# A change to a kernel

A Trainium2 kernel in Tile. Each change is traced through the code before it is run; then its result is given, and at the end why.

## The inputs

From the reference program:

~~~python
D_MODEL = 1024
BATCH = 1
SEQ = 256
DEPTH = 1
CHUNK = 64
CONV_DIM = D_MODEL
CONV_WIDTH = 31
GLA_HEADS = 4
GLA_DK = D_MODEL // 2
GLA_DV = D_MODEL
GLA_HK = GLA_DK // GLA_HEADS
GLA_HV = GLA_DV // GLA_HEADS
GATE_RANK = 16
GATE_TAU = 16.0
N_GROUPS = 8
EXPERTS_PER_GROUP = 8
N_EXPERTS = N_GROUPS * EXPERTS_PER_GROUP
TOP_K = 2
D_EXPERT = D_MODEL // 2
MOE_BLOCK = 128
LN_EPS = 1e-5
RMS_EPS = 1e-6
DEEPNORM_ALPHA = (2.0 * DEPTH) ** 0.25
DEEPNORM_BETA = (8.0 * DEPTH) ** -0.25
IN_SPLITS = (CONV_DIM, CONV_DIM, GLA_DK, GLA_DK, GLA_DV, GLA_DV, GATE_RANK, D_MODEL, D_MODEL)
D_IN_PROJ = sum(IN_SPLITS)
PLE_DIM = 256
EPS = 1e-6
LRU_WIDTH = 1024
LRU_BLOCKS = 8
LRU_BLOCK = LRU_WIDTH // LRU_BLOCKS
LRU_CONV = 4
LRU_C = 8.0
N_HEADS = 8
HEAD_DIM = 128
N_KV_HEADS = 2
GROUP = N_HEADS // N_KV_HEADS
ATTN_WIDTH = N_HEADS * HEAD_DIM
KV_WIDTH = N_KV_HEADS * HEAD_DIM
IDX_HEADS = 8
IDX_DIM = 64
TOPK_MAX = 256
Q_BLOCK = 128
N_BUCKETS = 32
MAX_DISTANCE = 128
D_FF = 3072
def setup_inputs(seed=0):
    out = dict(first_inputs(seed))
    for name, value in second_inputs(seed + 1).items():
        if name != "x":
            out[name + "_2"] = value
    return out
def setup_inputs(seed=0):
    import zlib
    import numpy as np
    out = dict(_drawn_inputs(seed))
    spreads = {}
    factors = {'b_in': 3.885,
     'conv_b': 3.681,
     'conv_ln_g': 2.86,
     'conv_ln_b': 5.34,
     'b_conv_out': 4.132,
     'b_gate_up': 3.554,
     'gla_norm_g': 3.708,
     'b_router_group': 6.873,
     'b_router_expert': 7.423,
     'lru_conv_b_2': 4.165,
     'lru_ba_2': 64.0,
     'lru_bx_2': 43.147,
     'q_norm_2': 8.0,
     'k_norm_2': 8.0,
     'ffn_conv_b_2': 8.0,
     'ple_norm_2': 7.568}
    for name, (base, spread) in spreads.items():
        noise = np.random.default_rng([zlib.crc32(name.encode()), seed]).standard_normal(out[name].shape)
        drawn = base * np.exp(spread * noise) if base else spread * noise
        out[name] = __import__('jax').numpy.asarray(drawn.astype(out[name].dtype))
    for name, factor in factors.items():
        out[name] = (out[name] * factor).astype(out[name].dtype)
    return out
~~~

## The kernel

This version passes the check below. Parts that the changes do not touch are left out, as marked.

~~~python
import math
from contextlib import ExitStack
import numpy as np
import concourse.bass as bass
import concourse.tile as tile
from concourse import mybir
F32 = mybir.dt.float32
F32R = mybir.dt.float32r
I32 = mybir.dt.int32
U32 = mybir.dt.uint32
AF = mybir.ActivationFunctionType
ALU = mybir.AluOpType
AX = mybir.AxisListType
PSUM = bass.MemoryType.PSUM
T = 256
D = 1024
P = 128
KC = D // P
NT = T // P
ALPHA = 2.0 ** 0.25
# ... lines 21 to 23 left out
N_EXP = 64
CAP = 32
N_BLK = 15
N_RING = (4, 1, 5)
# ... lines 28 to 40 left out
VEC = {}
ROW = {}
CON = {}
# ... lines 44 to 49 left out
NVEC = _pack(VEC, [
# ... lines 51 to 53 left out
    ("q_norm", 1), ("k_norm", 1), ("fconv_w", 72), ("fconv_b", 24), ("ln1_b", 8), ("ln1_g", 8), ("mix_norm", 8),
])
NROW = _pack(ROW, [
    ("b_k", 512), ("b_v", 1024), ("b_out", 1024),
    ("ln1_g", 1024), ("ln1_b", 1024), ("ln2_g", 1024), ("ln2_b", 1024),
    ("ffn_norm", 1024), ("ple_norm", 1024), ("b_rt", 72),
])
NCON = _pack(CON, [("ident", 128), ("sl", 128), ("su", 128), ("cind", 2), ("iota", 64), ("causal", 128), ("buck", 384)])
# ... lines 62 to 66 left out
def consts():
# ... lines 68 to 72 left out
    put("ident", np.eye(P))
# ... lines 74 to 85 left out
def layout(inp):
# ... lines 87 to 89 left out
    out["x"] = np.ascontiguousarray(x.reshape(NT, P, D).transpose(1, 0, 2)).reshape(P, NT * D)
    out["xT"] = np.ascontiguousarray(x.T.reshape(KC, P, T).transpose(1, 0, 2)).reshape(P, KC * T)
# ... lines 92 to 104 left out
    out["wsm"] = np.ascontiguousarray(wf.reshape(KC, P, -1).transpose(1, 0, 2)).reshape(P, -1)
# ... lines 106 to 111 left out
    wm = np.empty((N_EXP, 6, P, 2, 1024), np.float32)
    wm[:, 0:4, :, :, 0:512] = g["w1"][0].reshape(N_EXP, 4, 2, P, 512).transpose(0, 1, 3, 2, 4)
    wm[:, 0:4, :, :, 512:1024] = g["w3"][0].reshape(N_EXP, 4, 2, P, 512).transpose(0, 1, 3, 2, 4)
    wm[:, 4:6] = g["w2"][0].reshape(N_EXP, 4, P, 2, 512).transpose(0, 3, 2, 1, 4).reshape(N_EXP, 2, P, 2, 1024)
    out["wm"] = wm.reshape(N_EXP, 6, P, 2048)
# ... lines 117 to 127 left out
    out["wsm2"] = np.ascontiguousarray(w.reshape(KC, P, -1).transpose(1, 0, 2)).reshape(P, -1)
# ... lines 129 to 131 left out
    wp = g["w_ple_proj_2"][0].reshape(2, P, 2, 512).transpose(2, 1, 0, 3).reshape(2, P, D)
    out["wpp"] = np.ascontiguousarray(np.concatenate([wp, np.stack([pT, pT])], 2))
    out["rel"] = np.ascontiguousarray(g["rel_bias_2"])
    vec = {
# ... lines 136 to 141 left out
        "fconv_w": g["ffn_conv_w_2"][0], "fconv_b": g["ffn_conv_b_2"][0], "ln1_b": g["ln1_b"][0], "ln1_g": g["ln1_g"][0], "mix_norm": g["mix_norm_2"][0],
    }
    out["vec"] = np.ascontiguousarray(np.concatenate([_pcol(vec[n]) for n in VEC], 1))
    row = {
        "b_k": b1("k"), "b_v": b1("v"), "b_out": g["b_out"][0],
        "ln1_g": g["ln1_g"][0], "ln1_b": g["ln1_b"][0],
        "ln2_g": g["ln2_g"][0], "ln2_b": g["ln2_b"][0],
        "ffn_norm": g["ffn_norm_2"][0], "ple_norm": g["ple_norm_2"][0],
        "b_rt": np.concatenate([g["b_router_group"][0], g["b_router_expert"][0]]),
# ... lines 151 to 156 left out
class Builder:
    def __init__(self, tc, I, ctx):
        self.tc, self.nc, self.I = tc, tc.nc, I
# ... lines 160 to 162 left out
        self.after, self.ready, self.held = None, [], []
# ... lines 164 to 166 left out
        self.ring = pool(name="ring", bufs=N_RING[0])
        self.small = pool(name="small", bufs=2)
        self.psum = pool(name="psum", bufs=8, space=PSUM)
# ... lines 170 to 173 left out
        self.x1 = self.cpool.tile([P, NT, D], F32, tag="x1", name="x1")
        self.pa, self.pb = pool(name="pa", bufs=1), pool(name="pb", bufs=1)
        self.gain = self.cpool.tile([P, D], F32, tag="gain", name="gain")
    def nm(self, s):
        self.n += 1
        return f"{s}_{self.n}"
    def t(self, pool, shape, tag, dt=F32, bufs=None):
        kw = {} if bufs is None else {"bufs": bufs}
        return pool.tile(shape, dt, tag=tag, name=self.nm(tag), **kw)
    def ps(self):
        return self.t(self.psum, [P, 512], "ps")
    def v(self, name, i=0, n=1):
        o, _ = VEC[name]
        return self.vec[:, o + i:o + i + n]
    def c(self, name):
        o, n = CON[name]
        return self.con[:, o:o + n]
# ... lines 191 to 195 left out
    def spread_row(self, t, name):
        nc = self.nc
        o, w = ROW[name]
        nc.scalar.dma_start(t[0:1, :], self.I["row"][0:1, o:o + w])
        def part(c):
            ps = self.ps()
            nc.tensor.matmul(ps, self.ones[0:1, :], t[0:1, c:c + 512], start=True, stop=True)
            nc.scalar.copy(t[:, c:c + 512], ps)
        return [lambda c=c: part(c) for c in range(0, w, 512)]
    def load_gain(self, name):
        o, w = ROW[name]
        self.nc.sync.dma_start(self.gain, self.I["row"][0:1, o:o + w].to_broadcast([P, w]))
    def load(self, src, pool=None):
        w = self.t(pool or self.ring, [P, 2048], "w")
        self.nc.sync.dma_start(w, src)
        return w
    def next_w(self):
        self.wi += 1
        if self.ready:
            return self.ready.pop(0)
        return self.load(self.W[self.wi - 1])
    def pump(self, n=None):
        if n is None:
            while self.fg or self.bg:
                (self.fg or self.bg).pop(0)()
            return
        if self.fg:
            self.fg.pop(0)()
        for _ in range(min(n, len(self.bg))):
            self.bg.pop(0)()
    def split(self, src, shape, pool, tag="hl"):
# ... lines 227 to 230 left out
        late = lambda i: self.tc.issue_after(self.after[i].ins) if self.after is not None else ExitStack()
        for i in range(n):
            ks = slice(i * shape[1] // n, (i + 1) * shape[1] // n)
            with late(0):
                nc.scalar.copy(hi[:, ks], src[:, ks])
            with late(1):
                nc.vector.tensor_tensor(lo[:, ks], src[:, ks], hi[:, ks].bitcast(F32), ALU.subtract)
        self.pump(self.npump)
        return hi, lo
    def weights(self, k):
        v = lambda a: a.rearrange("p (k c) -> p k c", k=k)
        if self.held:
            hi, lo = self.held.pop(0)
            self.pump(self.npump)
            return v(hi), v(lo)
        return self.split(v(self.next_w()), [P, k, 2048 // k], self.hl)
# ... lines 247 to 254 left out
    def proj_T(self, n, xh, xl, evac, j0=0):
        nc = self.nc
        for j in range(j0, j0 + n):
            whole = self.wi in self.whole
            if not whole:
                hi, lo = self.weights(8)
# ... lines 261 to 282 left out
    def proj_tok(self, nk, xh, xl, evac, ahead=False):
        nc = self.nc
        pss = [self.ps() for _ in range(NT)]
        for kg in range(nk):
            hi, lo = self.weights(4)
# ... lines 288 to 302 left out
    def rpow(self, out, src, scale, eps):
        n = out.shape[-1]
        t = self.t(self.small, [P, n], "rp")
        self.nc.vector.tensor_scalar(t, src, scale, eps, ALU.mult, ALU.add)
# ... lines 307 to 323 left out
    def setup(self):
        nc, I = self.nc, self.I
# ... lines 326 to 328 left out
        self.xt = self.t(self.ring, [P, KC, T], "w")
        w = self.t(self.ring, [P, 2048], "w")
        for h in range(2):
            hs = slice(4 * h, 4 * h + 4)
            nc.sync.dma_start(self.xt[:, hs, :], I["xT"].rearrange("p (k t) -> p k t", k=KC)[:, hs, :])
            nc.sync.dma_start(w[:, h * 1024:(h + 1) * 1024], I["w1"][0][:, h * 1024:(h + 1) * 1024])
        self.ready += [w, self.load(I["w1"][1])]
        self.wsm = self.t(cp, [P, KC, 88], "wsm")
        self.rel = self.t(cp, [32, 8], "rel")
        nc.sync.dma_start(self.wsm, I["wsm"].rearrange("p (k c) -> p k c", k=KC))
# ... lines 339 to 341 left out
        o, n = ROW["b_rt"]
        self.b_rt = self.t(cp, [P, n], "b_rt")
        nc.sync.dma_start(self.b_rt[0:1, :], I["row"][0:1, o:o + n])
    def block1(self):
        nc, I, tc = self.nc, self.I, self.tc
        self.W, self.wi = I["w1"], 0
        ident = self.c("ident")
        with ExitStack() as es:
# ... lines 350 to 353 left out
            s = self.s1 = self.moe_ctx.enter_context(tc.tile_pool(name="s1", bufs=5))
            self.g8 = self.moe_ctx.enter_context(tc.tile_pool(name="g8", bufs=4))
# ... lines 356 to 359 left out
            def q4(shape):
                if not rest:
                    w = self.t(self.g8, [P, 2, 1024], "w")
                    rest.extend([w[:, 0, :], w[:, 1, :]])
                return rest.pop(0).rearrange("p (a b) -> p a b", a=shape[1])
# ... lines 365 to 367 left out
            xh, xl = s8([P, KC, T], F32R), s8([P, KC, T], F32R)
# ... lines 369 to 384 left out
            def dec0():
                ps = self.ps()
                for k in range(KC):
                    r = 32 * (k % 4)
                    nc.tensor.matmul(ps[r:r + 16, :T], self.wsm[:, k, 0:16], xtv[:, k, :], start=(k < 4), stop=(k >= 4),
                                     tile_position=(0, r), skip_group_check=True)
# ... lines 391 to 417 left out
            acc = self.t(self.pa, [P, 8, T], "w")
            cw = VEC["conv_w"][0]
            def tap(m, j):
                wj = self.vec[:, cw + m * CW + j:cw + m * CW + j + 1]
                d = CW - 1 - j
                a = acc[:, m, d:]
# ... lines 424 to 427 left out
            pa = {}
            def ev_g(j, o):
                sg = e2([P, 2, T])
                for i in range(2):
                    m = 2 * j + i
                    nc.scalar.activation(sg[:, i, :], o[:, i, :], AF.Sigmoid, bias=self.v("b_g", m))
                    nc.vector.scalar_tensor_tensor(u[:, m, :], pa[j][:, i, :], self.v("b_a", m), sg[:, i, :], ALU.add, ALU.mult)
                self.bg += [lambda m=m, k=k: tap(m, k) for k in reversed(range(CW)) for m in (2 * j, 2 * j + 1)]
            for i in range(4):
                self.proj_T(1, xh, xl, pa.__setitem__, i)
# ... lines 438 to 457 left out
            vt = self.x1
# ... lines 459 to 464 left out
            def state(t, hp):
                if hp == 0:
                    states.extend([q4([P, 4, 256]) for _ in range(2)])
                pss = [self.ps() for _ in range(2)]
# ... lines 469 to 500 left out
            def outT(t, hp):
# ... lines 502 to 506 left out
                for i in range(4):
                    nc.tensor.transpose(ps[:, i * P:(i + 1) * P], og[:, i * P:(i + 1) * P], ident)
                fs, ts = slice(4 * hp, 4 * hp + 4), slice(t * P, (t + 1) * P)
                y = e2([P, 4, P])
                nc.vector.tensor_tensor(y, ps.rearrange("p (i t) -> p i t", i=4), rT[:, fs, ts], ALU.mult)
                self.split_psum(oh[:, fs, ts], ol[:, fs, ts], y)
            st = lambda t, hp: (lambda: state(t, hp))
            ot = lambda t: [lambda: outT(t, 0), lambda: outT(t, 1)]
            self.fg += [st(0, 0), st(0, 1), nop, lambda: outs(0), st(1, 0), *ot(0), st(1, 1), nop, lambda: outs(1), nop, *ot(1)]
            def gate(b0):
                sg = [q4([P, 4, T]) for _ in range(2)]
                def ev(j, o):
                    for k in range(2):
                        b = b0 + 2 * j + k
                        nc.scalar.activation(sg[j // 2][:, 2 * (j % 2) + k, :], o[:, k, :], AF.Tanh, bias=hb[:, b:b + 1], scale=0.5)
                self.proj_T(4, xh, xl, ev)
                return sg
            self.early = [self.load(I["wm"][0, 0], s), self.load(I["wm"][0, 1], self.pb)]
            sgb = gate(8)
            sga = gate(0)
            while self.fg:
                self.fg.pop(0)()
            self.pump()
            zs = []
            self.conv_norm(acc, s8, q4, g4, zs)
            def ev_go(j, o):
                sv = sgb[j // 2][:, 2 * (j % 2):2 * (j % 2) + 2, :]
                nc.vector.scalar_tensor_tensor(sv, sv, 1.0, o, ALU.add, ALU.mult)
            self.proj_T(4, oh, ol, ev_go)
            self.pump()
            zh, zl = zs
            self.early += [self.load(I["wm"][0, 2 + j], p) for j, p in enumerate((s, s, self.g8))]
            mh, ml = self.t(late, [P, 8, T], "m", F32R), self.t(late, [P, 8, T], "m", F32R)
            def ev_c(j, o):
                sv = sga[j // 2][:, 2 * (j % 2):2 * (j % 2) + 2, :]
                js = slice(2 * j, 2 * j + 2)
                yc = e2([P, 2, T])
                for k in range(2):
                    nc.scalar.activation(yc[:, k, :], o[:, k, :], AF.Identity, bias=self.v("b_co", 2 * j + k))
                nc.vector.scalar_tensor_tensor(sv, sv, 1.0, yc, ALU.add, ALU.mult)
                nc.vector.tensor_tensor(sv, sv, sgb[j // 2][:, 2 * (j % 2):2 * (j % 2) + 2, :], ALU.add)
                nc.scalar.copy(mh[:, js, :], sv)
                nc.vector.tensor_tensor(ml[:, js, :], sv, mh[:, js, :].bitcast(F32), ALU.subtract)
            self.proj_T(4, zh, zl, ev_c)
            self.early.append(self.load(I["wm"][0, 5], self.pa))
            front.close()
            self.ring2 = self.moe_ctx.enter_context(tc.tile_pool(name="ring2", bufs=N_RING[1]))
            x1 = self.x1
            nc.sync.dma_start(x1, I["x"].rearrange("p (t d) -> p t d", t=NT))
# ... lines 556 to 561 stand in the diff
                xc = x1[:, t, c * 512:(c + 1) * 512]
                nc.vector.scalar_tensor_tensor(xc, o, 0.5, xc, ALU.mult, ALU.add)
                self.ln_stats(st, t, c, xc)
            def rbias0():
                ps = self.ps()
                for k in range(KC):
                    nc.tensor.matmul(ps[0:1, :72], self.v("ln1_b", k), self.wsm[:, k, 16:88], start=(k == 0), stop=False)
                nc.tensor.matmul(ps[0:1, :72], self.ones[0:1, 0:1], self.b_rt[0:1, :], start=False, stop=True)
                nc.scalar.copy(self.b_rt[0:1, :], ps[0:1, :72])
            def rbias1():
                ps = self.ps()
                nc.tensor.matmul(ps[:, :72], self.ones[0:1, :], self.b_rt[0:1, :], start=True, stop=True)
                nc.scalar.copy(self.b_rt, ps[:, :72])
            def rscale():
                wr = self.wsm[:, :, 16:88]
                nc.vector.tensor_tensor(wr, wr, self.v("ln1_g", 0, 8).rearrange("p (k o) -> p k o", o=1).to_broadcast([P, KC, 72]), ALU.mult)
            def rcenter():
                ps = self.ps()
                for k in range(KC):
                    nc.tensor.matmul(ps[:, :72], self.ones, self.wsm[:, k, 16:88], start=(k == 0), stop=(k == KC - 1))
                wr = self.wsm[:, :, 16:88]
                nc.vector.scalar_tensor_tensor(wr, ps[:, :72].rearrange("p (o n) -> p o n", o=1).to_broadcast([P, KC, 72]), -1.0 / D, wr,
                                               ALU.mult, ALU.add)
            pl = []
            def xT(c, t):
                ps = self.ps()
                ts = slice(t * P, (t + 1) * P)
                for i in range(4):
                    f = 4 * c + i
                    nc.tensor.transpose(ps[:, i * P:(i + 1) * P], x1[:, t, f * P:(f + 1) * P], ident)
                nc.scalar.copy(x1T[:, 4 * c:4 * c + 4, ts], ps.rearrange("p (i t) -> p i t", i=4))
            def logits(c, t):
# ... lines 594 to 600 stand in the diff
            self.pump()
            rs = [self.t(self.small, [P, 1], "rs1", bufs=2) for _ in range(NT)]
            nb = [self.t(self.small, [P, 1], "nb1", bufs=2) for _ in range(NT)]
            for t in range(NT):
                xT(1, t)
                mv = self.t(self.small, [P, 2], "bmv")
                nc.vector.bn_aggr(mv, st[:, t].rearrange("p a b -> p (a b)"))
# ... lines 608 to 614 stand in the diff
    def conv_norm(self, acc, s8, q4, g4, zs):
        nc = self.nc
        bc = lambda v: v.rearrange("p (o t) -> p o t", o=1).to_broadcast([P, 4, T])
        mean, diag = self.t(g4, [P, T], "mean"), self.t(g4, [P, NT, P], "diag")
        red = [self.t(g4, [P, T], "e", bufs=2) for _ in range(2)]
        over = lambda a: a.rearrange("p m t -> p t m")
        pv, rstd = [], []
        def n1():
            nc.vector.tensor_reduce(red[0], over(acc), AX.X, ALU.add)
        def n1b():
            ps = self.ps()
            nc.tensor.matmul(ps[:, :T], self.ones, red[0], start=True, stop=True)
            nc.scalar.mul(mean, ps[:, :T], 1.0 / D)
            pv.extend([self.ps(), self.ps()])
        def n2(h):
            hs = slice(4 * h, 4 * h + 4)
            nc.vector.tensor_tensor(acc[:, hs, :], acc[:, hs, :], bc(mean), ALU.subtract)
            sq = q4([P, 4, T])
            nc.scalar.activation(sq, acc[:, hs, :], AF.Square)
            nc.vector.tensor_reduce(red[h], over(sq), AX.X, ALU.add)
        def n3():
            for t in range(NT):
                for h in range(2):
                    nc.tensor.matmul(pv[t][:, 0:1], red[h][:, t * P:(t + 1) * P], self.ones[:, 0:1], start=(h == 0), stop=(h == 1))
            for t in range(NT):
                rs = self.t(self.small, [P, 1], "crs")
                self.rpow(rs, pv[t][:, 0:1], 1.0 / D, LN_EPS)
                nc.vector.tensor_scalar(diag[:, t, :], self.c("ident"), rs, None, ALU.mult)
        def n3b():
            ps = self.ps()
            nc.tensor.matmul(ps[:, :T], self.ones, diag.rearrange("p t c -> p (t c)"), start=True, stop=True)
            rstd.append(ps[:, :T])
            zs.extend([s8([P, 8, T], F32R), s8([P, 8, T], F32R)])
        def n4(h):
            zh, zl = zs
            hs = slice(4 * h, 4 * h + 4)
            nc.vector.tensor_tensor(acc[:, hs, :], acc[:, hs, :], bc(rstd[0]), ALU.mult)
            for m in range(4 * h, 4 * h + 4):
                nc.scalar.activation(acc[:, m, :], acc[:, m, :], AF.Silu, bias=self.v("cln_b", m), scale=self.v("cln_g", m))
            nc.scalar.copy(zh[:, hs, :], acc[:, hs, :])
# ... lines 655 to 666 stand in the diff
            room[0] += n
            a = q[:, room[0] - n:room[0]]
            for i, d in enumerate(shape[:1:-1]):
                a = a.rearrange("p (x y) -> p x y", y=d) if i == 0 else a.rearrange("p (x z) y -> p x z y", z=d)
            return a
        pl, rs = self.ln1
        lg = sm([P, NT, 72])
        m8 = sm([P, NT, 8])
# ... lines 675 to 681 stand in the diff
        gl = lg[:, :, 0:8]
        gm, oh, im = sm([P, NT]), sm(B8), sm([P, NT])
        nc.vector.tensor_reduce(gm, gl, AX.X, ALU.max)
        nc.vector.tensor_tensor(oh, gl, last(gm), ALU.is_equal)
        nc.vector.scalar_tensor_tensor(oh, oh, -100.0, io8, ALU.mult, ALU.add)
        nc.vector.tensor_reduce(im, oh, AX.X, ALU.min)
        nc.vector.tensor_tensor(oh, oh, last(im), ALU.is_equal)
        tmp = sm([P, NT, 8, 8])
        for t in range(NT):
            nc.vector.tensor_tensor(tmp[:, t], lg[:, t, 8:72].rearrange("p (g e) -> p e g", g=8),
                                    oh[:, t, :].rearrange("p (o g) -> p o g", o=1).to_broadcast([P, 8, 8]), ALU.mult)
        el, ee, v8 = sm(B8), sm(B8), sm(B8)
        nc.vector.tensor_reduce(el, tmp, AX.X, ALU.add)
        for t in range(NT):
            nc.vector.max(v8[:, t, :], el[:, t, :])
        nc.vector.tensor_copy(m8[:, :, 0:2], v8[:, :, 0:2])
        for t in range(NT):
            nc.vector.match_replace(ee[:, t, :], m8[:, t, :], el[:, t, :], -3.3e38)
        nc.vector.tensor_scalar(ee, ee, -3.3e38, None, ALU.is_equal)
        def spread(out, e, t):
            nc.vector.tensor_tensor(out.rearrange("p (g e) -> p g e", g=8),
                                    oh[:, t, :].rearrange("p (g o) -> p g o", o=1).to_broadcast([P, 8, 8]),
                                    e[:, t, :].rearrange("p (o e) -> p o e", o=1).to_broadcast([P, 8, 8]), ALU.mult)
        for t in range(NT):
            spread(ind[:, t, :], ee, t)
        ps = self.ps()
        nc.tensor.matmul(ps[:, 0:128], sel[:, 0, :], ind.rearrange("p t e -> p (t e)"), start=True, stop=False)
        nc.tensor.matmul(ps[:, 64:128], sel[:, 1, :], ind[:, 0, :], start=False, stop=True)
        nc.vector.scalar_tensor_tensor(self.rk, ps[:, 0:128].rearrange("p (t e) -> p t e", t=NT), 1.0, ind.bitcast(F32), ALU.add, ALU.mult)
        pc = self.ps()
# ... lines 712 to 718 stand in the diff
            nc.vector.tensor_tensor(ex, gl, last(gm), ALU.subtract)
            nc.scalar.activation(d, d, AF.Exp)
            nc.scalar.activation(ex, ex, AF.Exp)
            nc.vector.tensor_tensor(e1, el, last(v1), ALU.is_equal)
            nc.vector.tensor_scalar(od, d, 1.0, -1.0, ALU.subtract, ALU.mult)
            nc.vector.tensor_tensor(e1, e1, last(od), ALU.mult)
            nc.vector.tensor_tensor(e1, e1, last(d), ALU.add)
            nc.vector.tensor_tensor(e1, e1, ee, ALU.mult)
            nc.vector.tensor_reduce(se, ex, AX.X, ALU.add)
            nc.vector.scalar_tensor_tensor(w1, d, 1.0, se, ALU.add, ALU.mult)
            nc.vector.reciprocal(w1, w1)
            nc.vector.tensor_tensor(e1, e1, last(w1), ALU.mult)
            for t in range(NT):
                spread(self.wt[:, t, :], e1, t)
            nc.vector.tensor_copy(cnt, pc[:, :64])
            return cnt
# ... lines 735 to 746 stand in the diff
        nc = self.nc
        cs, n = slice(e0 * CAP, ne * CAP), (ne - e0) * CAP
        def part(k):
            ps = self.ps()
            for t in range(NT):
                nc.tensor.matmul(ps[:, :n], self.x1[:, t, k * P:(k + 1) * P], G[:, t, cs], start=(t == 0), stop=(t == NT - 1))
            if k % 2:
                nc.scalar.activation(xg[:, k, cs], ps[:, :n], AF.Identity, bias=self.v("ln1_b", k), scale=self.v("ln1_g", k))
            else:
                nc.vector.tensor_scalar(xg[:, k, cs], ps[:, :n], self.v("ln1_g", k), self.v("ln1_b", k), ALU.mult, ALU.add)
        return [lambda k=k: part(k) for k in range(KC)]
    def expert(self, wts, xg, c0, ys, r0, q, fill=None, rest=None, pre=()):
        nc = self.nc
        fill = list(fill or [])
        def more(r):
            if fill:
                with self.tc.issue_after(r.ins):
                    fill.pop(0)()
        pre = list(pre)
        for f in pre[:2]:
            f()
        pa = self.ps()
        for k in range(KC):
            for f in pre[k + 2:k + 3]:
                f()
            w = wts[k // 2][:, (k % 2) * 1024:(k % 2 + 1) * 1024]
            for j in range(4):
                r = nc.tensor.matmul(pa[j * 32:(j + 1) * 32, :256], xg[:, k, c0:c0 + CAP], w[:, j * 256:(j + 1) * 256],
                                 start=(k == 0), stop=(k == KC - 1), tile_position=(0, j * 32), skip_group_check=True)
            if k % 2:
                more(r)
        h = self.t(q, [64, 256], "h")
        nc.scalar.activation(h, pa[0:64, :256], AF.Silu)
        nc.vector.tensor_tensor(h, h, pa[64:128, :256], ALU.mult)
        pt = self.ps()
        for i in range(2):
            nc.tensor.transpose(pt[:, i * 64:(i + 1) * 64], h[:, i * P:(i + 1) * P], self.c("ident")[0:64, 0:64])
        hT = self.t(q, [P, 2, 2, CAP], "hT")
        nc.vector.tensor_copy(hT, pt[:, 0:128].rearrange("p (i a c) -> p i a c", i=2, a=2))
        for c in range(2):
            py = [self.ps() for _ in range(2)]
            for k in range(4):
                w = wts[4 + c][:, k * 512:(k + 1) * 512]
                for j in range(4):
                    r = nc.tensor.matmul(py[j % 2][j * 32:(j + 1) * 32, :P], hT[:, k % 2, k // 2, :], w[:, j * P:(j + 1) * P],
                                     start=(k == 0), stop=(k == 3), tile_position=(0, j * 32), skip_group_check=True)
            for j in range(4):
                eng = nc.scalar.copy if j % 2 else nc.vector.tensor_copy
                eng(ys[r0:r0 + CAP, c * 512 + j * P:c * 512 + (j + 1) * P], py[j % 2][j * 32:(j + 1) * 32, :P])
# ... lines 796 to 805 stand in the diff
        wm = self.I["wm"]
        with ExitStack() as es:
            es.enter_context(self.moe_ctx)
            pool = lambda **k: es.enter_context(tc.tile_pool(side="right", **k))
            q = pool(name="mq", bufs=2)
            s = pool(name="ms", bufs=1)
            self.rk = self.t(s, [P, NT, 64], "rk", bufs=1)
            self.wt = self.t(s, [P, NT, 64], "wt", bufs=1)
# ... lines 814 to 834 stand in the diff
                gs = slice(g * 4, (g + 1) * 4)
                G = self.t(s, [P, NT, 4 * CAP], "G")
                W = self.t(s, [P, NT, 4 * CAP], "W")
                ex = lambda a: a.rearrange("p (e o) -> p e o", o=1).to_broadcast([P, 4, CAP])
                Gv = [G[:, t].rearrange("p (e c) -> p e c", c=CAP) for t in range(NT)]
                n0 = 0 if g else 1
                if n0:
                    nc.vector.tensor_tensor(G[:, :, 0:CAP], iota[:, 1:CAP + 1].rearrange("p (o c) -> p o c", o=1).to_broadcast([P, NT, CAP]),
                                            rk[:, :, 0:1].to_broadcast([P, NT, CAP]), ALU.is_equal)
                for t in range(NT):
                    nc.vector.tensor_tensor(Gv[t][:, n0:], iota[:, 1:CAP + 1].rearrange("p (o c) -> p o c", o=1).to_broadcast([P, 4 - n0, CAP]),
# ... lines 846 to 851 stand in the diff
                    w = self.t(self.s1, [P, 2048], "w")
                    WT, ys = w[:, D:D + T], w[:, 0:D]
                def slot_weights():
                    for t in range(NT):
                        nc.vector.tensor_tensor(W[:, t].rearrange("p (e c) -> p e c", c=CAP), Gv[t], ex(wt[:, t, gs]), ALU.mult)
                    ps = self.ps()
                    for t in range(NT):
                        nc.tensor.transpose(ps[:, t * P:(t + 1) * P], W[:, t, :], self.c("ident"))
                    nc.scalar.copy(WT, ps[:, :T])
                if g:
                    for f in self.gather(G, xg, 4):
                        f()
                    slot_weights()
                for i in range(4):
                    e = 4 * g + i
                    wts = [load(wm[e, j]) for j in range(6)]
                    if e == 60:
                        lgb = self.t(self.pa, [P, 2048], "w")
                        lg, lb = lgb[:, 0:D], lgb[:, D:]
                        rows = self.spread_row(lg, "ln2_g") + self.spread_row(lb, "ln2_b")
                    if e == 62:
                        for f in rows:
                            f()
                    fill = rest = None
# ... lines 876 to 895 stand in the diff
                    j = N_BIAS * (e - E_BIAS)
                    if 0 <= j < T:
                        self.early_bias(j, min(N_BIAS, T - j), self.rel)
# ... lines 899 to 906 stand in the diff
            ss, dgs = self.t(self.small, [P, NT, 2], "rss"), []
            for t in range(NT):
                self.ln_stats(st, t, 1, self.acc[t][1])
                self.norm_end(self.x1[:, t, :], self.norm_gain(st, t, self.acc[t], self.x1[:, t, :], lg)[0], lb)
                for c in range(2):
                    last = self.sq_half(ss, t, c)
                dgs.append(self.rms_diag(ss, t))
            self.after = last, None
            r3.close()
            return dgs
    def moe_rest_tables(self, cnt, s):
        nc = self.nc
        f = lambda tag: self.t(s, [P, 64], tag, bufs=1)
        st, en = f("nbs"), f("nbe")
        w = self.t(s, [P, NT, 4 * CAP], "W")
        nb, tmp = w[:, 0, 0:64], w[:, 1, 0:64]
        nc.vector.tensor_scalar(nb, cnt, float(CAP), None, ALU.is_gt)
        for m in range(2, T // CAP):
            nc.vector.tensor_scalar(tmp, cnt, float(CAP * m), None, ALU.is_gt)
            nc.vector.tensor_tensor(nb, nb, tmp, ALU.add)
        nc.vector.tensor_tensor_scan(en, self.ones[:, 0:64], nb, 0.0, ALU.mult, ALU.add)
        nc.vector.tensor_tensor(st, en, nb, ALU.subtract)
        tot = self.t(s, [P, 1], "ntot", I32, bufs=1)
        nc.vector.tensor_copy(tot, en[:, 63:64])
        jc = self.t(s, [P, 1], "jc", bufs=1)
        nc.vector.memset(jc, 0.0)
        return st, en, tot, jc
    def moe_rest(self, tabs, rk, wt, s, q):
        nc, tc = self.nc, self.tc
        st, en, tot, jc = tabs
        iota = self.c("iota")
        total = nc.values_load(tot[0:1, 0:1], min_val=0, max_val=N_BLK)
        with tc.If(total > 0):
            with tc.For_i(0, total, 1):
                S = self.t(s, [P, 64], "rS", bufs=1)
                a = self.t(s, [P, 64], "ra", bufs=1)
                nc.vector.tensor_scalar(S, st, jc, None, ALU.is_le)
                nc.vector.tensor_scalar(a, en, jc, None, ALU.is_gt)
                nc.vector.tensor_tensor(S, S, a, ALU.mult)
                ef = self.t(s, [P, 2], "ref", bufs=1)
                ei = self.t(s, [P, 1], "rei", I32, bufs=1)
                nc.vector.tensor_tensor(a, S, iota, ALU.mult)
                nc.vector.tensor_reduce(ef[:, 0:1], a, AX.X, ALU.add)
                nc.vector.tensor_copy(ei, ef[:, 0:1])
                nc.vector.tensor_scalar(a, st, jc, -1.0, ALU.subtract, ALU.mult)
# ... lines 952 to 957 left out
                for t in range(NT):
                    for i, src in enumerate((rk, wt)):
                        nc.vector.tensor_tensor(a, S, src[:, t, :], ALU.mult)
# ... lines 961 to 965 left out
                e = nc.sync.value_load(ei[0:1, 0:1], min_val=0, max_val=N_EXP - 1)
                wts = [self.load(self.I["wm"][bass.ds(e, 1), j].rearrange("o p c -> (o p) c"), self.s1 if j < 2 else self.ring)
                       for j in range(6)]
                tail = self.t(self.s1, [P, 2048], "w")
                ys, WT = tail[:, 0:D], tail[:, D:D + T]
                xg = tail[:, D + T:D + 2 * T].rearrange("p (k c) -> p k c", k=KC)
# ... lines 972 to 974 left out
                for t in range(NT):
                    nc.tensor.transpose(ps[0:CAP, t * P:(t + 1) * P], Wr[:, t, :], self.c("ident"))
                nc.vector.tensor_copy(WT[0:CAP, :], ps[0:CAP, :T])
                self.expert(wts, xg, 0, ys, 0, q)
                for f in self.combine(WT, ys, CAP):
                    f()
    def early_bias(self, j0, n, rel):
        nc = self.nc
        o, _ = CON["buck"]
        ps = self.ps()
# ... lines 985 to 989 left out
    def sq_half(self, ss, t, c):
        return self.nc.scalar.activation(self.ps(), self.x1[:, t, c * 512:(c + 1) * 512], AF.Square, scale=D ** -0.5, accum_out=ss[:, t, c:c + 1])
# ... lines 992 to 997 left out
    def rms_diag(self, ss, t):
        dg = self.c("buck")[:, t * P:(t + 1) * P]
        self.nc.vector.tensor_scalar(dg, self.c("ident"), self.rms_scale(ss, t), None, ALU.mult)
        return dg
    def rms_T(self, ss, q, hi, lo, t):
        nc = self.nc
        rs = self.rms_scale(ss, t)
        xs = self.t(q, [P, D], "q", bufs=self.nq)
        for b in range(2):
            bs = slice(b * 512, (b + 1) * 512)
            nc.vector.scalar_tensor_tensor(xs[:, bs], self.x1[:, t, bs], rs, self.gain[:, bs], ALU.mult, ALU.mult)
            ps = self.ps()
            for i in range(4):
                f = 4 * b + i
                nc.tensor.transpose(ps[:, i * P:(i + 1) * P], xs[:, f * P:(f + 1) * P], self.c("ident"))
            ks, ts = slice(4 * b, 4 * b + 4), slice(t * P, (t + 1) * P)
            self.split_psum(hi[:, ks, ts], lo[:, ks, ts], ps.rearrange("p (i t) -> p i t", i=4))
    def rms_cols(self, dgs, hi, lo, name):
        nc = self.nc
        pss = [self.ps().rearrange("p (i t) -> p i t", i=2) for _ in range(4)]
        for t in range(NT):
            for k in range(KC):
                nc.tensor.matmul(pss[k // 2][:, k % 2, t * P:(t + 1) * P], self.x1[:, t, k * P:(k + 1) * P], dgs[t], start=True, stop=True)
        for k in range(KC):
# ... lines 1022 to 1042 left out
    def ple(self, c):
        nc = self.nc
        w = self.t(self.ring, [P, 2048], "w")
        nc.sync.dma_start(w[:, 0:1536], self.I["wpp"][c])
        pss = []
        for t in range(NT):
            pss.append(self.ps())
            for k in range(2):
                nc.tensor.matmul(pss[t], w[:, D + k * T + t * P:D + k * T + (t + 1) * P], w[:, k * 512:(k + 1) * 512],
                                 start=(k == 0), stop=(k == 1))
        return pss
    def block2(self, out, dgs):
        nc, I, tc = self.nc, self.I, self.tc
        self.W, self.wi, self.whole = I["w2"], 0, ()
        x = self.x1
        ident = self.c("ident")
        def q4(shape, dt=F32):
            return self.t(qp, shape, "q", dt)
        with ExitStack() as es:
# ... lines 1062 to 1073 left out
            wab = self.load(I["wab"]).rearrange("p (n d) -> p n d", n=16)
            xh, xl = s8([P, KC, T], F32R), s8([P, KC, T], F32R)
            self.after = self.after[0], self.rms_cols(dgs, xh, xl, "mix_norm")[1]
            self.load_gain("ffn_norm")
# ... lines 1078 to 1146 left out
            def ktrans():
                psk = self.ps()
                for t in range(NT):
                    for h in range(2):
                        nc.tensor.transpose(psk[:, h * T + t * P:h * T + (t + 1) * P], kv[:, t, h * P:(h + 1) * P], ident)
                nc.scalar.mul(kT, psk.rearrange("p (h t) -> p h t", h=2), gk)
            bg(knorm)
            qT = self.t(self.pa, [P, 8, T], "w")
            pss = [self.ps() for _ in range(NT)]
# ... lines 1156 to 1173 left out
            wsm2 = self.t(self.ring, [P, KC, 72], "w")
            nc.sync.dma_start(wsm2, I["wsm2"].rearrange("p (k c) -> p k c", k=KC))
            wsh, wsl = self.split(wsm2, [P, KC, 72], self.hl)
            kiT = self.t(at, [P, T], "kiT")
            ps = self.ps()
            for k in range(KC):
                nc.tensor.matmul(ps[0:72, :T], wsh[:, k, :], xh[:, k, :], start=(k == 0), stop=False)
                nc.tensor.matmul(ps[0:72, :T], wsh[:, k, :], xl[:, k, :], start=False, stop=False)
                nc.tensor.matmul(ps[0:72, :T], wsl[:, k, :], xh[:, k, :], start=False, stop=(k == KC - 1))
# ... lines 1183 to 1187 left out
            def wiswap():
                ps = self.ps()
                for t in range(NT):
                    nc.tensor.transpose(ps[:, t * 8:(t + 1) * 8], wiT[64:72, t * P:(t + 1) * P], ident[64:72, 64:72])
# ... lines 1192 to 1227 left out
            def soft(t, h):
# ... lines 1229 to 1239 left out
                sm = self.t(self.small, [P, 1], "asm", bufs=4)
                nc.vector.tensor_reduce(mx, bs, AX.X, ALU.max, negate=True)
                nc.scalar.activation(bs, bs, AF.Exp, bias=mx, accum_out=sm)
                nc.vector.reciprocal(sm, sm)
                nc.vector.tensor_scalar(bs, bs, sm, None, ALU.mult)
                Ls[t, h] = L
            def probT(t, h):
                L = Ls.pop((t, h))
                pt = self.ps()
                for b in range(t + 1):
                    nc.tensor.transpose(pt[:, b * P:(b + 1) * P], L[:, b * P:(b + 1) * P], ident)
# ... lines 1251 to 1259 left out
            sm = [sf[0] + sf[1], pr[0] + pr[1]]
# ... lines 1261 to 1263 left out
            for i in range(8):
                seq += [tp[1][i], sm[0][i]] + sm[1][i - LAG:i - LAG + 1 if i >= LAG else 0]
            for i in range(8, 16):
                seq += [sm[0][i], sm[1][i - LAG]]
            self.bg += seq + sm[1][16 - LAG:]
# ... lines 1269 to 1286 left out
            sgb = [q4([P, 4, T]) for _ in range(2)]
# ... lines 1288 to 1319 left out
            pp = self.t(self.pa, [P, NT, D], "w")
            def ple_norm(c):
                hi, lo = s8([P, KC, T], F32R), s8([P, KC, T], F32R)
# ... lines 1323 to 1329 left out
            self.load_gain("ple_norm")
            inner.close()
            qp = es.enter_context(tc.tile_pool(name="q3", bufs=4))
            sf = es.enter_context(tc.tile_pool(name="sf", bufs=2))
# ... lines 1334 to 1336 left out
            for i in range(12):
                gt = q4([P, 2, T])
                if i % 4 == 0:
                    pl, tg = (s, "s") if i < 8 else (sf, "sf")
                    hh.append(self.t(pl, [P, 8, T], tg, F32R))
                    hl.append(self.t(pl, [P, 8, T], tg, F32R))
# ... lines 1343 to 1380 left out
def kernel(**inputs):
# ... lines 1382 to 1385 left out
    arrays, I = {}, {}
    for name, a in lay.items():
        arrays[f"in_{name}_dram"] = a
        I[name] = nc.dram_tensor(f"in_{name}_dram", a.shape, mybir.dt.from_np(a.dtype), kind="ExternalInput").ap()
    out = nc.dram_tensor("out_0_dram", (1, T, D), F32, kind="ExternalOutput").ap()
# ... lines 1391 to 1398 left out
~~~

## The check

Each version is built for the chip and then run in the instruction-level simulator with its race detector on. The run must end, and the outputs must be finite and agree with the reference within bounds. A version can fail by a data race, a semaphore race, a deadlock, NaN or inf, wrong values, a read of memory that it has not written, or a refusal by the build. The simulator fills memory that was never written with NaN and refuses most reads of bytes that still belong to an earlier tile. Tile gives a tile its slot at its first write; tiles of one tag take their slots in the order in which the code first writes them, while other ready work may be reordered; a deadlock over slots is found when the kernel is built.

## Change 1, to the kernel above

~~~diff
--- before.py
+++ after.py
@@ -556,6 +556,8 @@
             self.load_gain("b_out")
             for t in range(NT):
                 nc.vector.scalar_tensor_tensor(x1[:, t, :], x1[:, t, :], ALPHA, self.gain, ALU.mult, ALU.add)
+            self.load_gain("ln1_b")
+            nc.scalar.mul(self.gain, self.gain, ALPHA)
             x1T = self.t(s, [P, KC, T], "w")
             st = self.t(self.small, [P, NT, 2, 6], "bst", bufs=1)
             def ev_o(c, t, o):
@@ -594,7 +596,8 @@
                 if c == 0:
                     pl.append(self.ps())
                 for k in range(4 * c, 4 * c + 4):
-                    nc.tensor.matmul(pl[t][:, :72], x1T[:, k, t * P:(t + 1) * P], self.wsm[:, k, 16:88], start=(k == 0), stop=(k == KC - 1))
+                    r = nc.tensor.matmul(pl[t][:, :72], x1T[:, k, t * P:(t + 1) * P], self.wsm[:, k, 16:88], start=(k == 0), stop=(k == KC - 1))
+                return r
             self.fg += [rbias0, rscale, rbias1, rcenter, nop, lambda: xT(0, 0), lambda: xT(0, 1), lambda: (logits(0, 0), logits(0, 1))]
             for c in range(2):
                 self.proj_tok(2, mh, ml, lambda t, o: ev_o(c, t, o))
@@ -608,7 +611,12 @@
                 self.rpow(rs[t], mv[:, 1:2], 1.0, LN_EPS)
                 nc.vector.tensor_scalar(nb[t], mv[:, 0:1], rs[t], -1.0, ALU.mult, ALU.mult)
             for t in range(NT):
-                logits(1, t)
+                r = logits(1, t)
+            self.acc = [[self.ps() for _ in range(2)] for _ in range(NT)]
+            with tc.issue_after(r.ins):
+                for t in range(NT):
+                    for c in range(2):
+                        nc.tensor.matmul(self.acc[t][c], ident, self.gain[:, c * 512:(c + 1) * 512], start=True, stop=True)
             for t in range(NT):
                 nc.scalar.activation(x1[:, t, :], x1[:, t, :], AF.Identity, bias=nb[t], scale=rs[t])
             self.ln1 = pl, rs
@@ -655,12 +663,11 @@
             nc.vector.tensor_tensor(zl[:, hs, :], acc[:, hs, :], zh[:, hs, :].bitcast(F32), ALU.subtract)
         n1()
         self.fg += [n1b, lambda: n2(0), lambda: n2(1), n3, n3b, lambda: n4(0), lambda: n4(1)]
-    def route(self, sel, ind):
+    def route(self, q, sel, ind):
         nc = self.nc
         ident = self.c("ident")
         nc.scalar.copy(sel[:, 0, :], self.c("su"))
         nc.scalar.copy(sel[:, 1, :], self.ones)
-        q = self.gain
         room = [0]
         def sm(shape):
             n = int(np.prod(shape[1:]))
@@ -675,7 +682,6 @@
         nc.vector.memset(m8, 3.4e38)
         for t in range(NT):
             nc.vector.scalar_tensor_tensor(lg[:, t, :], pl[t][:, :72], rs[t], self.b_rt, ALU.mult, ALU.add)
-        self.acc = [[self.ps() for _ in range(2)] for _ in range(NT)]
         B8 = [P, NT, 8]
         last = lambda a: a.rearrange("p (t o) -> p t o", o=1).to_broadcast(B8)
         io8 = self.c("iota")[:, 0:8].rearrange("p (o e) -> p o e", o=1).to_broadcast(B8)
@@ -712,7 +718,7 @@
         for t in range(NT):
             nc.tensor.matmul(pc[:, :64], sel[:, 1, :], ind[:, t, :], start=(t == 0), stop=(t == 1))
         d, od, se, w1 = sm([P, NT]), sm([P, NT]), sm([P, NT]), sm([P, NT])
-        ex, e1, cnt = sm(B8), sm(B8), sm([P, 64])
+        ex, e1, cnt = sm(B8), sm(B8), self.b_rt[:, 0:64]
         def weights():
             v1, v2 = v8[:, :, 0:1].rearrange("p t o -> p (t o)"), v8[:, :, 1:2].rearrange("p t o -> p (t o)")
             nc.vector.tensor_tensor(d, v2, v1, ALU.subtract)
@@ -735,12 +741,11 @@
         return weights
     def residual(self, ln):
         nc = self.nc
-        g, b = ln[:, 0:D], ln[:, D:2 * D]
+        g, y = ln[:, 0:D], ln[:, D:2 * D]
         def part(t):
-            nc.vector.scalar_tensor_tensor(self.gain, self.x1[:, t, :], ALPHA, g, ALU.mult, ALU.mult)
-            nc.vector.scalar_tensor_tensor(self.gain, b, ALPHA, self.gain, ALU.mult, ALU.add)
+            nc.vector.scalar_tensor_tensor(y, self.x1[:, t, :], ALPHA, g, ALU.mult, ALU.mult)
             for c in range(2):
-                nc.tensor.matmul(self.acc[t][c], self.c("ident"), self.gain[:, c * 512:(c + 1) * 512], start=False, stop=True,
+                nc.tensor.matmul(self.acc[t][c], self.c("ident"), y[:, c * 512:(c + 1) * 512], start=False, stop=True,
                                  skip_group_check=True)
         return [lambda t=t: part(t) for t in range(NT)]
     def gather(self, G, xg, ne, e0=0):
@@ -796,10 +801,10 @@
             if c == 0 and rest:
                 rest()
         return r
-    def combine(self, WT, ys, rows=P, start=False):
+    def combine(self, WT, ys, rows=P):
         def part(c, t):
             self.nc.tensor.matmul(self.acc[t][c], WT[:rows, t * P:(t + 1) * P], ys[:rows, c * 512:(c + 1) * 512],
-                                  start=start, stop=True, skip_group_check=True)
+                                  start=False, stop=True, skip_group_check=True)
         return [lambda c=c, t=t: part(c, t) for c in range(2) for t in range(NT)]
     def moe(self):
         nc, tc = self.nc, self.tc
@@ -814,21 +819,19 @@
             r3 = es.enter_context(ExitStack())
             ring3 = r3.enter_context(tc.tile_pool(name="ring3", bufs=N_RING[2], side="right"))
             sel = self.t(s, [P, 2, P], "W", F32R)
-            weights = self.route(sel, self.t(s, [P, T], "WT", F32R)[:, 0:P].rearrange("p (t e) -> p t e", t=NT))
+            weights = self.route(self.t(s, [P, D], "ys"), sel, self.t(s, [P, T], "WT", F32R)[:, 0:P].rearrange("p (t e) -> p t e", t=NT))
             rk, wt = self.rk, self.wt
             iota = self.c("iota")
             turn = [self.s1, self.pb, self.s1, self.s1, self.g8, self.pa] + [self.ring2] * N_RING[1] + [self.g8] * 3 \
                 + [self.s1] + [self.ring] * N_RING[0] + [ring3] * N_RING[2] + [self.s1]
             self.nl = 6
-            last = [self.g8] * 4 + [self.ring2, ring3], [self.s1] * 4 + [self.ring] * 2, [ring3] * 4 + [self.ring] * 2
-            last = last[0] + last[1] + last[2] + last[0]
             def load(src):
                 if self.early:
                     return self.early.pop(0)
-                if e >= N_EXP - 4:
-                    return self.load(src, last.pop(0))
                 pool = turn[self.nl % len(turn)]
                 self.nl += 1
+                if pool is self.pa and e >= N_EXP - 4:
+                    pool = ring3
                 return load(src) if pool is self.pb and self.rb is not None else self.load(src, pool)
             self.rb = None
             for g in range(16):
@@ -846,6 +849,8 @@
                                             ex(rk[:, t, gs])[:, n0:], ALU.is_equal)
                 xg = self.t(s, [P, KC, 4 * CAP], "xg")
                 pre = self.gather(G, xg, 1) if n0 else ()
+                if g == 0:
+                    cnt = weights()
                 if g < 15:
                     WT, ys = self.t(s, [P, T], "WT"), self.t(s, [P, D], "ys")
                 else:
@@ -876,20 +881,18 @@
                     if e == N_EXP - 1:
                         fill, comb = self.combine(*late), self.combine(WT, ys)
                         rest = comb[0]
-                        self.moe_rest(tabs, rk, wt, s, q)
                     r = self.expert(wts, xg, i * CAP, ys, i * CAP, q, fill, rest, pre if e == 0 else ())
                     if e == 0:
                         for f in self.gather(G, xg, 4, 1):
                             f()
-                        cnt = weights()
                         slot_weights()
                     if e == 1:
                         tabs = self.moe_rest_tables(cnt, s)
-                    if e == 3:
+                    if e == 9:
                         ln1 = self.t(self.s1, [P, 2048], "w")
-                        ln1_rows = self.spread_row(ln1[:, 0:D], "ln1_g") + self.spread_row(ln1[:, D:], "ln1_b")
-                    if e == 4:
-                        for f in ln1_rows + self.residual(ln1):
+                        ln1_row = self.spread_row(ln1[:, 0:D], "ln1_g")
+                    if e == 10:
+                        for f in ln1_row + self.residual(ln1):
                             f()
                     if e == E_BIAS:
                         self.rb = self.t(self.pb, [P, 8, T], "w")
@@ -899,8 +902,9 @@
                 late = WT, ys
                 if g != 14:
                     with tc.issue_after(r.ins):
-                        for f in [comb[1], comb[2], comb[3]] if g == 15 else self.combine(WT, ys, start=(g == 0)):
+                        for f in comb[1:] if g == 15 else self.combine(WT, ys):
                             f()
+            self.moe_rest(tabs, rk, wt, s, q)
             st = self.t(self.small, [P, NT, 2, 6], "bst", bufs=1)
             for t in range(NT):
                 self.ln_stats(st, t, 0, self.acc[t][0])
~~~

### Trace

1. Hunks in order.
   - block1: after the `b_out` adds, `load_gain("ln1_b")` refills `self.gain`, and `nc.scalar.mul` scales it in place.
   - `logits` returns its last matmul. `self.acc` (four `ps` banks) is created here, and four `start=True` matmuls write it under `issue_after`.
   - `route` takes scratch `q`, loses its `self.acc` line, and puts `cnt` in `self.b_rt[:, 0:64]`.
   - `residual` uses `y = ln[:, D:2*D]` and no bias row. `combine` always has `start=False`.
   - `moe`: `q` is a tile of tag "ys"; list `last` goes, and `pa` becomes `ring3` from e=60.
   - `weights()` moves ahead of `ys`; ln1 moves to e=9 and 10; `moe_rest` moves behind the group loop.

2. `self.gain`. Does the new DMA overwrite `b_out` too early? Its readers are the two `scalar_tensor_tensor(x1[:, t, :], ..., self.gain, ...)`, traced before the load, so Tile orders write after read. The load waits on VectorE, which waits on the x and `b_out` DMAs, both earlier on the sync queue, so there is no cycle. The mul is a [128,1024] fp32 SBUF operation on ScalarE, which is legal. The other old writers of gain were route's scratch and residual's temporary, and both are gone. The printed next write is `load_gain("ffn_norm")` in block2. The four matmuls read `ALPHA * ln1_b`.

3. The accumulator arithmetic. Before: `combine(..., start=(g == 0))` at g=0, then residual added ALPHA·x1·g + ALPHA·b. Now `matmul(self.acc[t][c], ident, self.gain[:, c*512:...], start=True)` writes ALPHA·b into all 512 columns of 128 partitions. The Trainium skill says on its PSUM page that a first_mm matmul clears bits over the bank and written quadrants, then overwrites. Each bank is written whole, so every later `start=False` adds. Combine g=0 adds, and the residual at e=10 adds `x1 * ALPHA * g`. x1 was normalised after the acc matmuls and changes only in the final norm. Each term is counted once. Closed by residual's missing b line paired with the preload.

4. PSUM slots, eight in all. At the preload: `pl` 2 + acc 4 = 6; the xT banks are drained by `nc.scalar.copy(x1T...)`. route then takes `ps` and `pc`: 8 even if pl were still live, and `lg` has read pl before that. Does anything need a ninth? `pc` lives until `tensor_copy(cnt, pc[:, :64])`, now called before expert 0. Gather banks are one per `part`. Expert 0 has four banks beside acc for pa, pt and py×2, the same budget as later experts, where acc was already live. No wait points to a later instruction, so this closes.

5. Order of preload against logits. `r = logits(1, t)` leaves r as the last matmul of t=1, because the loop variable is bound in `logits` and `return r` follows the loop. Both r and the new instructions are TensorE. The fg lambda's returned tuple is unused. Different banks are written, so no group is cleared: `pl[0]` and `pl[1]` are their own tiles.

6. Scratch `q` in tag "ys". Size: lg 144, m8 16, gm+im 4, oh 16, tmp 128, el/ee/v8 48, four [P,NT] 8, ex/e1 32, total 396 of 1024 printed columns. The tile is [P, D], so `q[:, a:b]` fits. Tag "ys" appears with one slot by the pool's `bufs=1`. The second "ys" tile is created for g=0 and first written by expert 0's evacuation. Is q read after that? `weights()` reads v8, gl, gm, el, ee and oh; it is called in `if g == 0: cnt = weights()` above the `ys` line. Its result is in `self.wt` and b_rt. With the old call site after expert 0 it would have been a cycle on the slot if `weights()` had to wait for the `ys` write; the move rules that out.

7. `cnt` in b_rt. `b_rt` is filled on all partitions by `nc.scalar.copy(self.b_rt, ps[:, :72])` in rbias1. Its last reader is `lg ... self.b_rt` in route, before `tensor_copy(cnt, ...)`. `moe_rest_tables(cnt, s)` at e=1 reads 64 columns. The printed code shows no other reader. Closed.

8. ln1 at e=9. Turn has 6+1+3+1+4+5+1 = 21 entries; s1 sits at 0, 2, 3, 10, 20. While nothing is skipped, load j of expert e is at 6e+j. s1 loads before ln1 are at 31, 41, 42, 44, 45, 52. With five slots, ln1 takes that of 41 (e=6), already past. Expert 10 uses 60..65: s1 at 62, 63, 65, replacing 42, 44, 45 of expert 7. Expert 11's 66 replaces 52; expert 12's 73 replaces ln1, released by the residual after expert 10. No wait goes forward. E_BIAS is left out; a skip of pb only shifts positions and each load still waits on an older tile.
   Are bytes of ln1 unwritten when read? `spread_row` writes row 0 by DMA and all partitions by the two copies, giving g. `y` is written whole by VectorE before its matmuls. For t=1 the y write is held by Tile behind t=0's matmuls.

9. Loads of e=60..63. Group 15's `w` is one s1 tile held until the final combine, leaving four s1 slots. The worst window of six is 20, 0, (1 skipped), 2, 3, 4, 5: four s1, one g8, one pa turned ring3. Does it fit? Four needed, four free once earlier experts finish, so exactly enough. ring3: at most five in one window (15..19), five buffers. ring: four against four. g8: positions 4, 7, 8, 9 against four.
   `pa` holds `lgb` from e=60; the line `if pool is self.pa and e >= N_EXP - 4` keeps later loads out, and `lgb` waits only for an expert below 60. pb is skipped by `self.rb is not None`; E_BIAS's value is left out, though the removed list was not what filled rb. No cycle shows.

10. `moe_rest` at the end. Needs: two s1 loads plus `tail` (three of five), four ring, and q tiles. All expert 63 weights are read by then, and group 15's `w` is released by `comb[1:]`. Previously expert 63's weights were held during it, which is why `last` avoided s1 and ring there. `tabs`, rk and wt have own tags or b-side tiles in `s`. The left-out lines of its tiles are untouched. Its `combine(WT, ys, CAP)` adds with `start=False`, rows 32, into acc after the fills. `ln_stats(st, t, 0, self.acc[t][0])` follows it, so the overflow blocks are counted. Only `lgb` and acc stay live across the If; neither pool is loaded there except through `ps`, where four banks remain.

11. Order at the last expert. `fill` is group 14's combine, run inside expert 63; `rest = comb[0]` runs after c=0; `comb[1:]` is (0,1), (1,0), (1,1), the same three as before. `r` is the expert's return, on TensorE. `late` is set after use. `last` is later rebound to `sq_half`, in its own use. No removed name is still read: `combine` has no caller with `start`, and `route` has one caller with three arguments.

12. Weighing: sums agree, the slots fit, and each moved read has its writer. The riskiest access is route's scratch in the single "ys" slot, closed by `cnt = weights()` standing above `ys = self.t(s, [P, D], "ys")`. The tightest count is s1 with four loads beside group 15's tile, which fits. The remaining doubt lies in left-out constants. A pass is forecast.

Verdict before the run: it passes the check (chance of passing: 84 in 100).

### Result

The version passed the check. It also gave the right result on a Trainium2 chip.

## Why change 1 passed

A near version deadlocked:

~~~text
DeadlockException: Deadlock detected!
Tile w_376_3236 (needed by I-3237, InstDMACopy from kernel.py::210) is waiting for a slot of tag 'w' of pool 'ring2' (bufs=1); all of that tag's slots are held by w_312_2868.
Tile w_389_3331 (needed by I-3332, InstDMACopy from kernel.py::210) is waiting for a slot of tag 'w' of pool 'ring' (bufs=4); all of that tag's slots are held by w_317_2878, w_331_2987, w_332_2989, w_333_2991.
Tile W_328_2967 (needed by I-2968, InstTensorScalarPtr from kernel.py::927) is waiting for a slot of tag 'W' of pool 'ms' (bufs=1); all of that tag's slots are held by W_283_2690.
[cut]
~~~

From that version to this one:

~~~diff
--- before.py
+++ after.py
@@ -719,5 +719,5 @@
             nc.tensor.matmul(pc[:, :64], sel[:, 1, :], ind[:, t, :], start=(t == 0), stop=(t == 1))
         d, od, se, w1 = sm([P, NT]), sm([P, NT]), sm([P, NT]), sm([P, NT])
-        ex, e1, cnt = sm(B8), sm(B8), sm([P, 64])
+        ex, e1, cnt = sm(B8), sm(B8), self.b_rt[:, 0:64]
         def weights():
             v1, v2 = v8[:, :, 0:1].rearrange("p t o -> p (t o)"), v8[:, :, 1:2].rearrange("p t o -> p (t o)")
~~~

The weakest place is route's scratch `q`, `self.t(s, [P, D], "ys")`, in pool `ms` with one slot per tag. Group 0's `ys` needs that slot at expert 0's evacuation, so `q` must have had its last read by then.

Two lines secure this. `cnt = weights()` stands above the `ys` tile, so the routing scratch is read before expert 0. `cnt` is `self.b_rt[:, 0:64]`, so the count outlives `q`. `b_rt` is free by then: its last printed read is the `lg` line in route.

The near version kept the early call but put `cnt` in `sm([P, 64])`, inside `q`. `moe_rest_tables(cnt, s)` reads it at `e == 1`, after expert 0, so `q` stays held while expert 0's `ys` write waits for its slot. The cut message names no `ys` line. It shows `W_328_2967`, needed by the `InstTensorScalarPtr` I-2968 and likely the tile of `nb`, whose first write is the read of `cnt`, waiting for `W_283_2690`, likely group 0's `W`. `slot_weights` uses that `W` after expert 0, likely blocked behind the `ys` wait. The `ring2` and `ring` lines are likely later weight loads stuck behind this.

The deciding rule comes from the check's text: a tile gets its slot at its first write, in code order within a tag.

The trace in hindsight. The pass was reached. Step 6 decided it: it found the single `ys` slot and noted the result "is in self.wt and b_rt".

Step 12 is false in "closed by `cnt = weights()` standing above": the near version has that order too and deadlocked. Here it is closed by that order together with `cnt` in `b_rt`, outside `q`.

Step 10 is false in "Only `lgb` and acc stay live across the If": the `ident` columns of `con` are read afterwards by `rms_diag`.

Recounted and right: 396 columns in step 6, 21 `turn` entries and the s1 loads in step 8, four s1 in step 9's window.

Steps 8 and 9 left `E_BIAS` open; the pass settles that its slots fit. Step 6's "it would have been a cycle on the slot" for the old call site is tested by neither run, since both versions call `weights()` early.

To carry over. When scratch moves into a one-slot tag, find the last read of every slice cut from it, including a slice returned to the caller, and check that it precedes the first write of that tag's next tile.
